# Two-layer hybrid encoder with gated FFNs, linear recurrence and decay attention

A Trainium2 kernel in Tile, and a series of changes to it. Each change is traced through the code, then its result is given.

Each of two layers runs a gated FFN, a mixer (causal convolution, gated recurrence and sixteen-head attention with forget gates) and a second FFN over 256 tokens of width 1024. Weights stream by DMA through three `raw` buffers; ACT and DVE split each piece into a high and a low `F32R` part in rings of seven, and TensorE forms three products per piece into PSUM. Transposes, evacuations and attention steps are Python generators ("chains"), which `hook` steps after each `visit` by a modelled clock and which `need` runs to their end. The instructions are emitted under `tc.manual_schedule()`, and Tile places the semaphores. `new_nat` keeps in `ring`, for each of the last four `nat` tiles, a list of the chains that read it, and finishes the oldest tile's chains before it hands out a fifth.

## The inputs

The reference program's inputs, by name, type and shape:

~~~text
x: float32 [1, 256, 1024]
g_ffn1: float32 [2, 1024]
w_up1: float32 [2, 1024, 5632]
w_down1: float32 [2, 2816, 1024]
g_mix: float32 [2, 1024]
w_in: float32 [2, 1024, 7184]
b_gate: float32 [2, 2048]
conv_w: float32 [2, 4, 1024]
conv_b: float32 [2, 1024]
w_a: float32 [2, 8, 128, 128]
b_a: float32 [2, 1024]
w_x: float32 [2, 8, 128, 128]
b_x: float32 [2, 1024]
lam: float32 [2, 1024]
g_q: float32 [2, 64]
g_k: float32 [2, 64]
b_forget: float32 [2, 16]
w_lru_out: float32 [2, 1024, 1024]
w_attn_out: float32 [2, 1024, 1024]
w_o: float32 [2, 1024, 1024]
g_ffn2: float32 [2, 1024]
w_up2: float32 [2, 1024, 5632]
w_down2: float32 [2, 2816, 1024]
~~~

## The kernel

This version passes the check below.

~~~python
from contextlib import ExitStack
import concourse.bass as bass
import concourse.tile as tile
from concourse import mybir
from concourse._compat import with_exitstack
from concourse.masks import make_identity
F32 = mybir.dt.float32
F32R = mybir.dt.float32r
AF = mybir.ActivationFunctionType
ALU = mybir.AluOpType
AX = mybir.AxisListType
P = 128
D = 1024
KD = D // P
T = 256
NT = T // P
L = 2
FF = 2816
H = 16
DH = 64
EPS = 1e-6
OFF_LX, OFF_LG, OFF_Q, OFF_K, OFF_V, OFF_F = 0, 1024, 2048, 3072, 4096, 5120
OFF_GA = OFF_F + H
OFF_GB = OFF_GA + D
BIG = 1e30
FMAX = 3.0e38
RING = 7
RAW = 3
NSLOT = 12
NNAT = 4
LEAD = 3
SLACK = 1.5
IDLE = 1.0
DEBUG = True
class Sched:
    def __init__(self):
        self.t = {"p": 0.0, "a": 0.0, "d": 0.0, "g": 0.0}
        self.chains = []
        self.pump = None
    def use(self, eng, cost, dep=0.0):
        self.t[eng] = max(self.t[eng], dep, 0.0 if eng == "p" else 0.0) + cost
        return self.t[eng]
    @property
    def now(self):
        return self.t["p"]
    def add(self, gen, first=0.0, bg=False):
        c = [first, gen, bg]
        self.chains.append(c)
        return c
    def step(self, c, force=False):
        try:
            r = next(c[1])
            if not isinstance(r, float):
                if force:
                    self.need(r)
                r = self.now
            c[0] = r
        except StopIteration:
            c[0] = None
            if c in self.chains:
                self.chains.remove(c)
    def busy(self):
        return max(self.t["a"], self.t["d"]) - self.now
    def hook(self):
        self.pump(LEAD)
        for bg in (False, True):
            for c in list(self.chains):
                if c[2] == bg and c[0] is not None and c[0] <= self.now and not (bg and self.busy() > SLACK):
                    self.step(c)
        if self.busy() < IDLE:
            self.pump(RING + 1)
    def need(self, c):
        while c[0] is not None:
            self.t["p"] = max(self.t["p"], c[0])
            self.step(c, True)
def act_c(n, ap=0):
    return 0.19 + 0.00083 * n + 0.09 * ap
def dve_c(n):
    return 0.10 + 0.00104 * n
@with_exitstack
def hybrid_encoder_kernel(
    ctx: ExitStack,
    tc: tile.TileContext,
    x_in, g_ffn1, w_up1, w_down1, g_mix, w_in, b_gate, conv_w, conv_b,
    w_a, b_a, w_x, b_x, lam, g_q, g_k, b_forget, w_lru_out, w_attn_out,
    w_o, g_ffn2, w_up2, w_down2, out,
):
    nc = tc.nc
    S = Sched()
    const = ctx.enter_context(tc.tile_pool(name="const", bufs=1))
    raw_p = ctx.enter_context(tc.tile_pool(name="raw", bufs=RAW))
    whi_p = ctx.enter_context(tc.tile_pool(name="whi", bufs=RING))
    wlo_p = ctx.enter_context(tc.tile_pool(name="wlo", bufs=RING))
    slot_p = ctx.enter_context(tc.tile_pool(name="slot", bufs=1))
    nat_p = ctx.enter_context(tc.tile_pool(name="nat", bufs=NNAT))
    tmp_p = ctx.enter_context(tc.tile_pool(name="tmp", bufs=3))
    att_p = ctx.enter_context(tc.tile_pool(name="att", bufs=2))
    sm_p = ctx.enter_context(tc.tile_pool(name="sm", bufs=2))
    ps_x = ctx.enter_context(tc.tile_pool(name="ps_x", bufs=2, space=bass.MemoryType.PSUM))
    ps_y = ctx.enter_context(tc.tile_pool(name="ps_y", bufs=2, space=bass.MemoryType.PSUM))
    ps_z = ctx.enter_context(tc.tile_pool(name="ps_z", bufs=4, space=bass.MemoryType.PSUM))
    cnt = [0]
    def nm(s):
        cnt[0] += 1
        return f"{s}_{cnt[0]}"
    def new(pool, shape, tag, dt=F32):
        return pool.tile(shape, dt, tag=tag, name=nm(tag))
    ring = []
    def new_nat(n=512):
        if len(ring) >= NNAT:
            for c in ring.pop(0):
                S.need(c)
        user = []
        ring.append(user)
        return new(nat_p, [P, n], "nat"), user
    def bank(pool, tag):
        return pool.tile([P, 512], F32, tag=tag, name=nm(tag))
    free_slots = list(range(NSLOT))
    def slot(shape, dt=F32):
        i = free_slots.pop(0)
        t = slot_p.tile(shape, dt, tag=f"s{i}", name=nm(f"s{i}"))
        return [t, i]
    def free(s):
        free_slots.append(s[1])
        s[0] = None
    def f32(ap):
        return ap.bitcast(F32)
    def bc(ap, n):
        return ap.unsqueeze(2).to_broadcast([ap.shape[0], ap.shape[1], n])
    hcs = []
    def plan(w, r0, c0, nk, ncol):
        hcs.append((w[r0:r0 + nk * P, c0:c0 + ncol].rearrange("(k p) n -> p k n", p=P), nk, ncol))
    def plan_block(w, c0, ncol=512):
        nk = 1024 // ncol
        for i in range(KD // nk):
            plan(w, i * nk * P, c0, nk, ncol)
    def plan_group(w, c0):
        for hf in range(2):
            plan_block(w, c0 + 512 * hf)
    CH = [(c * 512, min(512, FF - c * 512)) for c in range(6)]
    def plan_down(w, c):
        r0, n = CH[c]
        for hf in range(2):
            for i in range(n // 256):
                plan(w, r0 + 256 * i, hf * 512, 2, 512)
    def plan_ffn(wu, wd):
        for c, (f0, n) in enumerate(CH):
            plan_block(wu, f0, n)
            plan_block(wu, FF + f0, n)
            if c == 5:
                for hf in range(2):
                    for i in range(2):
                        plan(wd, CH[4][0] + 256 * i, hf * 512, 2, 512)
                    plan(wd, CH[5][0], hf * 512, 2, 512)
            elif c:
                plan_down(wd, c - 1)
    def plan_mix(l):
        wi = w_in[l]
        plan_group(wi, OFF_LG)
        plan_group(wi, OFF_LX)
        plan_group(wi, OFF_V)
        for hf in range(2):
            plan_block(wi, OFF_Q + 512 * hf)
            plan_block(wi, OFF_K + 512 * hf)
        plan_group(wi, OFF_GA)
        plan_group(wi, OFF_GB)
        plan_group(w_lru_out[l], 0)
        plan_group(w_attn_out[l], 0)
        plan_group(w_o[l], 0)
    for l in range(L):
        plan_ffn(w_up1[l], w_down1[l])
        plan_mix(l)
        plan_ffn(w_up2[l], w_down2[l])
    NHC = len(hcs)
    raws = {}
    ready = {}
    used = [0] * NHC
    nxt = {"dma": 0, "split": 0, "pos": 0}
    def emit_dma():
        i = nxt["dma"]
        if i >= NHC:
            return
        nxt["dma"] += 1
        src, nk, ncol = hcs[i]
        t = new(raw_p, [P, nk, ncol], "raw")
        nc.sync.dma_start(out=t, in_=src)
        raws[i] = t
    def emit_split():
        i = nxt["split"]
        nxt["split"] += 1
        src, nk, ncol = hcs[i]
        t = raws.pop(i)
        hi = new(whi_p, [P, nk, ncol], "whi", F32R)
        lo = new(wlo_p, [P, nk, ncol], "wlo", F32R)
        nc.scalar.copy(hi, t)
        a = S.use("a", act_c(1024), 0)
        nc.vector.tensor_tensor(out=lo, in0=t, in1=f32(hi), op=ALU.subtract)
        S.use("d", dve_c(1024), a)
        ready[i] = (hi, lo)
        emit_dma()
    def can_split():
        i = nxt["split"]
        return i < NHC and i in raws and (i < RING or used[i - RING] == NT)
    def pump(lead):
        if can_split() and nxt["split"] - nxt["pos"] <= lead:
            emit_split()
    S.pump = pump
    def get_hc(i):
        while nxt["split"] <= i:
            assert can_split()
            emit_split()
        nxt["pos"] = max(nxt["pos"], i)
        return ready[i]
    def visit(i, acc, lhs, k0, tok, first, last, fin=None):
        hi, lo = get_hc(i)
        _, nk, ncol = hcs[i]
        xh, xl = lhs
        ts = slice(tok * P, tok * P + P)
        for kk in range(nk):
            st, sp = first and kk == 0, last and kk == nk - 1
            nc.tensor.matmul(acc, lhsT=xh[:, k0 + kk, ts], rhs=hi[:, kk, :], start=st, stop=False)
            nc.tensor.matmul(acc, lhsT=xh[:, k0 + kk, ts], rhs=lo[:, kk, :], start=False, stop=False)
            nc.tensor.matmul(acc, lhsT=xl[:, k0 + kk, ts], rhs=hi[:, kk, :], start=False, stop=sp)
        S.use("p", nk * 3 * ncol / 2400.0)
        used[i] += 1
        if used[i] == NT:
            ready.pop(i)
        if fin is not None:
            fin()
        S.hook()
    hpos = [0]
    def take(n):
        i = hpos[0]
        hpos[0] += n
        return i
    def block(lhs, evac, pool, tag, ncol=512):
        nk = 1024 // ncol
        n = KD // nk
        i0 = take(n)
        for tok in range(NT):
            acc = bank(pool, tag)[:, :ncol]
            for i in range(n):
                visit(i0 + i, acc, lhs, i * nk, tok, i == 0, i == n - 1,
                      (lambda tok=tok, acc=acc: evac(tok, acc)) if i == n - 1 else None)
    ident = const.tile([P, P], F32, name="ident")
    upper = const.tile([P, P], F32, name="upper")
    ones = const.tile([P, P], F32, name="ones")
    posm = const.tile([P, 2 * P], F32, name="posm")
    selb = const.tile([P, H], F32, name="selb")
    sela = const.tile([P, H], F32, name="sela")
    addb = const.tile([P, 1], F32, name="addb")
    adda = const.tile([P, 1], F32, name="adda")
    mhalf = const.tile([P, 8], F32, name="mhalf")
    lft = const.tile([P, NT, P], F32, name="lft")
    NROW = 90
    rows_s = slot([NROW, L, P])
    rows = rows_s[0]
    cols = const.tile([P, L, NROW], F32, name="cols")
    gqm = const.tile([P, L], F32, name="gqm")
    g1row = const.tile([KD, P], F32, name="g1row")
    g1col = const.tile([P, KD], F32, name="g1col")
    bfb = const.tile([P, L, H], F32, name="bfb")
    xn = const.tile([P, NT, D], F32, name="xn")
    ssq = const.tile([P, NT, 2], F32, name="ssq")
    msum = const.tile([P, NT], F32, name="msum")
    rstd = const.tile([P, NT], F32, name="rstd")
    R_G1, R_GM, R_G2, R_CW, R_CB, R_BA, R_BX, R_LAM, R_GQ, R_GK = 0, 8, 16, 24, 56, 64, 72, 80, 88, 89
    def load_rows(l):
        for r0, src in ((R_G1, g_ffn1), (R_GM, g_mix), (R_G2, g_ffn2), (R_CB, conv_b),
                        (R_BA, b_a), (R_BX, b_x), (R_LAM, lam)):
            nc.gpsimd.dma_start(out=rows[r0:r0 + KD, l, :], in_=src[l].rearrange("(k p) -> k p", p=P))
        nc.gpsimd.dma_start(out=rows[R_CW:R_CW + 32, l, :], in_=conv_w[l].rearrange("w (k p) -> (w k) p", p=P))
        for r0, src in ((R_GQ, g_q), (R_GK, g_k)):
            for e in range(2):
                nc.gpsimd.dma_start(out=rows[r0:r0 + 1, l, e * DH:(e + 1) * DH], in_=src[l:l + 1, :])
        nc.gpsimd.dma_start(out=bfb[:, l, :], in_=b_forget[l].partition_broadcast(P))
    def prep_cols(l):
        ps = bank(ps_z, "z")
        nc.tensor.transpose(ps[:, :NROW], rows[:, l, :], ident[:NROW, :NROW])
        nc.vector.tensor_copy(cols[:, l, :], ps[:, :NROW])
        nc.vector.tensor_scalar(out=gqm[:, l:l + 1], in0=cols[:, l, R_GQ:R_GQ + 1], scalar1=-(DH ** -0.5),
                                scalar2=None, op0=ALU.mult)
    def load_x(tok, hf):
        nc.sync.dma_start(out=xn[:, tok, hf * 512:(hf + 1) * 512],
                          in_=x_in[0, tok * P:(tok + 1) * P, hf * 512:(hf + 1) * 512])
    def quad(src, dst_ps):
        for j in range(4):
            nc.tensor.transpose(dst_ps[:, j * P:(j + 1) * P], src[:, j * P:(j + 1) * P], ident)
        S.use("p", 0.24)
    def split_bank(t, hi, lo, dep):
        nc.scalar.copy(hi, t)
        a = S.use("a", act_c(512), dep)
        nc.vector.tensor_tensor(out=lo, in0=t, in1=f32(hi), op=ALU.subtract)
        return S.use("d", dve_c(512), a)
    def norm_sum(tok, hf):
        junk = new(tmp_p, [P, 512], "tmp")
        nc.scalar.activation(junk, xn[:, tok, hf * 512:(hf + 1) * 512], AF.Square,
                             accum_out=ssq[:, tok, hf:hf + 1])
        a = S.use("a", act_c(512, 1), 0)
        if hf == 1:
            ms = msum[:, tok:tok + 1]
            nc.vector.tensor_tensor(out=ms, in0=ssq[:, tok, 0:1], in1=ssq[:, tok, 1:2], op=ALU.add)
            S.use("d", 0.1, a)
            nc.vector.tensor_scalar(out=ms, in0=ms, scalar1=1.0 / D, scalar2=EPS, op0=ALU.mult, op1=ALU.add)
            S.use("d", 0.1, a)
            nc.gpsimd.tensor_tensor(out=rstd[:, tok:tok + 1], in0=ms, in1=mhalf[:, 0:1], op=ALU.pow)
    def xT_chain(tok, hf, gcol, xT, dep):
        yield dep
        ps = bank(ps_z, "z")
        quad(xn[:, tok, hf * 512:(hf + 1) * 512], ps)
        dep = S.now
        t = new(tmp_p, [P, 4, P], "tmp")
        nc.vector.tensor_tensor(out=t, in0=ps.rearrange("p (k t) -> p k t", k=4),
                                in1=bc(gcol[:, hf * 4:hf * 4 + 4], P), op=ALU.mult)
        dep = S.use("d", dve_c(512), dep)
        ks, ts = slice(hf * 4, hf * 4 + 4), slice(tok * P, (tok + 1) * P)
        split_bank(t, xT[0][0][:, ks, ts], xT[1][0][:, ks, ts], dep)
        norm_sum(tok, hf)
    def new_xT():
        return [slot([P, KD, T], F32R), slot([P, KD, T], F32R)]
    def x_update(tok, hf, acc, alpha, nxt_norm):
        xs = xn[:, tok, hf * 512:(hf + 1) * 512]
        nc.vector.scalar_tensor_tensor(out=xs, in0=acc, scalar=alpha, in1=xs, op0=ALU.mult, op1=ALU.add)
        dep = S.use("d", dve_c(512), S.now)
        if nxt_norm is None:
            nc.sync.dma_start(out=out[0, tok * P:(tok + 1) * P, hf * 512:(hf + 1) * 512], in_=xs)
            return
        gcol, xT, done = nxt_norm
        done.append(S.add(xT_chain(tok, hf, gcol, xT, dep), dep))
    def rs(tok):
        return rstd[:, tok:tok + 1]
    def ffn(xT, nxt_norm):
        lhs = (xT[0][0], xT[1][0])
        hT = {}
        hch = {}
        dacc = {}
        def h_chain(c, tok, h, dep):
            yield dep
            f0, n = CH[c]
            m = n // P
            ps = bank(ps_z, "z")
            for j in range(m):
                nc.tensor.transpose(ps[:, j * P:(j + 1) * P], h[:, j * P:(j + 1) * P], ident)
            S.use("p", 0.06 * m)
            v = ps.rearrange("p (k t) -> p k t", k=4)[:, :m, :]
            hi = hT[c][0][:, 0, :m, tok * P:(tok + 1) * P]
            lo = hT[c][0][:, 1, :m, tok * P:(tok + 1) * P]
            split_bank(v, hi, lo, S.now)
        def down(c, tok, hf, i0, last):
            f0, n = CH[c]
            m = n // 256
            if (tok, hf) not in dacc:
                dacc[tok, hf] = bank(ps_x, "x") if tok == 0 else bank(ps_y, "y")
            S.need(hch[c, tok])
            src = (hT[c][0][:, 0], hT[c][0][:, 1])
            for i in range(m):
                fin = None
                if last and i == m - 1:
                    fin = lambda: x_update(tok, hf, dacc[tok, hf], 0.5, nxt_norm)
                visit(i0 + i, dacc[tok, hf], src, 2 * i, tok, c == 0 and i == 0, last and i == m - 1, fin)
        for c, (f0, n) in enumerate(CH):
            hT[c] = slot([P, 2, 4, T], F32R)
            s, us = {}, {}
            def ev_g(tok, acc):
                s[tok], us[tok] = new_nat(n)
                nc.scalar.activation(s[tok], acc, AF.Silu, scale=rs(tok))
                S.use("a", act_c(n, 1), S.now)
            def ev_u(tok, acc):
                nc.vector.scalar_tensor_tensor(out=s[tok], in0=acc, scalar=rs(tok), in1=s[tok],
                                               op0=ALU.mult, op1=ALU.mult)
                dep = S.use("d", dve_c(n), max(S.now, S.t["a"]))
                hch[c, tok] = S.add(h_chain(c, tok, s[tok], dep), dep)
                us[tok].append(hch[c, tok])
            block(lhs, ev_g, ps_z, "z", n)
            block(lhs, ev_u, ps_z, "z", n)
            if 0 < c < 5:
                for hf in range(2):
                    i0 = take(2)
                    for tok in range(NT):
                        down(c - 1, tok, hf, i0, False)
                free(hT[c - 1])
        for s_ in xT:
            free(s_)
        i0 = take(6)
        for tok in range(NT):
            for hf in range(2):
                down(4, tok, hf, i0 + 3 * hf, False)
                down(5, tok, hf, i0 + 3 * hf + 2, True)
        free(hT[4])
        free(hT[5])
    fw = {}
    def load_mix_small(l):
        r = new(tmp_p, [P, KD, H], "tmp")
        nc.sync.dma_start(out=r, in_=w_in[l, :, OFF_F:OFF_F + H].rearrange("(k p) n -> p k n", p=P))
        hi = const.tile([P, KD, H], F32R, tag="fwh", name=nm("fwh"))
        lo = const.tile([P, KD, H], F32R, tag="fwl", name=nm("fwl"))
        nc.scalar.copy(hi, r)
        nc.vector.tensor_tensor(out=lo, in0=r, in1=f32(hi), op=ALU.subtract)
        fw[l] = (hi, lo)
    def logsig(dst, src, n):
        e = new(sm_p, [P, n], "ls_e")
        z = new(sm_p, [P, n], "ls_z")
        z2 = new(sm_p, [P, n], "ls_z2")
        p = new(sm_p, [P, n], "ls_p")
        v = nc.vector
        v.scalar_tensor_tensor(out=e, in0=src, scalar=-1.0, in1=src, op0=ALU.mult, op1=ALU.min)
        nc.scalar.activation(e, e, AF.Exp)
        v.tensor_scalar(out=z, in0=e, scalar1=2.0, scalar2=None, op0=ALU.add)
        v.reciprocal(z, z)
        v.tensor_tensor(out=z, in0=z, in1=e, op=ALU.mult)
        v.tensor_tensor(out=z2, in0=z, in1=z, op=ALU.mult)
        v.tensor_scalar(out=p, in0=z2, scalar1=1.0 / 15.0, scalar2=None, op0=ALU.mult)
        for m in (13, 11, 9, 7, 5, 3):
            v.scalar_tensor_tensor(out=p, in0=p, scalar=1.0 / m, in1=z2, op0=ALU.add, op1=ALU.mult)
        v.scalar_tensor_tensor(out=p, in0=p, scalar=1.0, in1=z, op0=ALU.add, op1=ALU.mult)
        v.tensor_scalar(out=z, in0=src, scalar1=0.0, scalar2=None, op0=ALU.min)
        v.scalar_tensor_tensor(out=dst, in0=p, scalar=-2.0, in1=z, op0=ALU.mult, op1=ALU.add)
        S.use("a", 0.3, S.now)
        S.use("d", 1.6, S.now)
    def mix(l, xT, nxt_norm):
        lhs = (xT[0][0], xT[1][0])
        col = lambda r, n=1: cols[:, l, r:r + n]
        todo = []
        dbg("mix")
        gT = slot([P, KD, T])
        def gT_chain(tok, hf, nat, dep):
            yield dep
            ps = bank(ps_z, "z")
            quad(nat, ps)
            nc.scalar.copy(gT[0][:, hf * 4:hf * 4 + 4, tok * P:(tok + 1) * P],
                           ps.rearrange("p (k t) -> p k t", k=4))
            S.use("a", act_c(512), S.now)
        for hf in range(2):
            def ev_lg(tok, acc):
                nat, us = new_nat()
                nc.scalar.activation(nat, acc, AF.Gelu_apprx_tanh, scale=rs(tok))
                dep = S.use("a", act_c(512, 1), S.now)
                us.append(S.add(gT_chain(tok, hf, nat, dep), dep))
                todo.extend(us)
            block(lhs, ev_lg, ps_x, "x")
        wax = slot([P, 2, KD, P])
        nc.sync.dma_start(out=wax[0][:, 0], in_=w_a[l].rearrange("n c d -> c n d"))
        nc.sync.dma_start(out=wax[0][:, 1], in_=w_x[l].rearrange("n c d -> c n d"))
        xr = slot([P, KD, T])
        ri = [slot([P, KD, T]), slot([P, KD, T])]
        conv_c = []
        lxn = {}
        def conv_chain(hf, nats, dep):
            yield dep
            for jj in range(2):
                ps = bank(ps_z, "z").rearrange("p (j t) -> p j t", j=2)
                for j in range(2):
                    for tok in range(NT):
                        c0 = (2 * jj + j) * P
                        nc.tensor.transpose(ps[:, j, tok * P:(tok + 1) * P], nats[tok][:, c0:c0 + P], ident)
                S.use("p", 0.24)
                for j in range(2):
                    n = hf * 4 + 2 * jj + j
                    z, y = ps[:, j, :], xr[0][:, n, :]
                    nc.scalar.activation(y, z, AF.Identity, scale=col(R_CW + 3 * 8 + n), bias=col(R_CB + n))
                    a = S.use("a", act_c(T, 2), S.now)
                    for s in (1, 2, 3):
                        nc.vector.scalar_tensor_tensor(
                            out=y[:, s:], in0=z[:, :T - s], scalar=col(R_CW + (3 - s) * 8 + n), in1=y[:, s:],
                            op0=ALU.mult, op1=ALU.add)
                        S.use("d", dve_c(T), a)
                yield S.now
        for hf in range(2):
            def ev_lx(tok, acc):
                nat, us = new_nat()
                nc.scalar.activation(nat, acc, AF.Copy, scale=rs(tok))
                dep = S.use("a", act_c(512, 1), S.now)
                lxn[hf, tok] = nat, us
                if tok == NT - 1:
                    conv_c.append(S.add(conv_chain(hf, (lxn[hf, 0][0], lxn[hf, 1][0]), dep), dep))
                    for t_ in range(NT):
                        lxn[hf, t_][1].append(conv_c[hf])
            block(lhs, ev_lx, ps_x, "x")
        dbg("f")
        lf = new(sm_p, [P, NT, H], "lf")
        fps = bank(ps_z, "z").rearrange("p (t n) -> p t n", n=256)
        for tok in range(NT):
            ts = slice(tok * P, (tok + 1) * P)
            i = 0
            for k in range(KD):
                for a_, b_ in ((0, 0), (0, 1), (1, 0)):
                    nc.tensor.matmul(fps[:, tok, :H], lhsT=lhs[a_][:, k, ts], rhs=fw[l][b_][:, k, :],
                                     start=(i == 0), stop=(i == 3 * KD - 1))
                    i += 1
            nc.vector.scalar_tensor_tensor(out=lf[:, tok, :], in0=fps[:, tok, :H], scalar=rs(tok),
                                           in1=bfb[:, l, :], op0=ALU.mult, op1=ALU.add)
            S.use("d", 0.15, S.now)
            S.use("p", 1.3)
        ghT = [None, None]
        cl = new(sm_p, [P, KD], "cl")
        ncl = new(sm_p, [P, KD], "ncl")
        cum = att_p.tile([P, T], F32R, tag="cum", name=nm("cum"), bufs=1)
        def lru_chain():
            for n in range(KD):
                if n in (0, 4):
                    S.need(conv_c[n // 4])
                    yield S.t["d"]
                ps = bank(ps_z, "z").rearrange("p (g t) -> p g t", g=2)
                for g in range(2):
                    nc.tensor.matmul(ps[:, g, :], lhsT=wax[0][:, g, n, :], rhs=xr[0][:, n, :], start=True, stop=True)
                S.use("p", 0.86)
                for g, rb in ((0, R_BA), (1, R_BX)):
                    nc.scalar.activation(ri[g][0][:, n, :], ps[:, g, :], AF.Sigmoid, bias=col(rb + n))
                    S.use("a", act_c(T, 1), S.now)
                yield S.now
            free(wax)
            th = slot([P, KD, T])
            ll = new(sm_p, [P, KD], "ll")
            logsig(ll, col(R_LAM, KD), KD)
            nc.vector.tensor_scalar(out=cl, in0=ll, scalar1=-8.0, scalar2=None, op0=ALU.mult)
            nc.vector.tensor_scalar(out=ncl, in0=ll, scalar1=8.0, scalar2=None, op0=ALU.mult)
            lfs = new(sm_p, [P, NT * H], "lfs")
            logsig(lfs, lf.rearrange("p t n -> p (t n)"), NT * H)
            for g in range(4):
                nc.vector.tensor_copy(lft[:, :, g * 32:g * 32 + H], lfs.rearrange("p (t n) -> p t n", n=H))
            dep = S.use("d", 0.4)
            yield S.now
            r, i_, t_ = ri[0][0], ri[1][0], th[0]
            for hf in range(2):
                ks = slice(hf * 4, hf * 4 + 4)
                nc.vector.tensor_tensor(out=i_[:, ks], in0=i_[:, ks], in1=xr[0][:, ks], op=ALU.mult)
                S.use("d", dve_c(1024))
                for n in range(hf * 4, hf * 4 + 4):
                    nc.scalar.activation(t_[:, n, :], r[:, n, :], AF.Tanh, scale=cl[:, n:n + 1])
                    nc.scalar.activation(r[:, n, :], r[:, n, :], AF.Exp, scale=ncl[:, n:n + 1])
                    S.use("a", 2 * act_c(T, 1), S.now)
                    if n % 2:
                        yield S.now
                if hf == 0:
                    ps = bank(ps_z, "z")
                    nc.tensor.matmul(ps[:, 0:P], lhsT=lft[:, 0, :], rhs=upper, start=True, stop=True)
                    nc.tensor.matmul(ps[:, P:T], lhsT=lft[:, 0, :], rhs=ones, start=True, stop=False)
                    nc.tensor.matmul(ps[:, P:T], lhsT=lft[:, 1, :], rhs=upper, start=False, stop=True)
                    S.use("p", 0.7)
                    hi = att_p.tile([P, T], F32R, tag="cumh", name=nm("cumh"), bufs=1)
                    nc.scalar.copy(hi, ps[:, :T])
                    a = S.use("a", act_c(T), S.now)
                    for q in range(4):
                        sl = slice(32 * q, 32 * q + 32)
                        if q % 2 == 0:
                            nc.vector.tensor_copy(cum[sl], f32(hi[sl]))
                        else:
                            nc.vector.tensor_tensor(out=cum[sl], in0=ps[sl, :T], in1=f32(hi[sl]), op=ALU.subtract)
                        S.use("d", dve_c(T), a)
                    yield S.now
            for hf in range(2):
                ks = slice(hf * 4, hf * 4 + 4)
                nc.vector.tensor_tensor(out=xr[0][:, ks], in0=r[:, ks], in1=r[:, ks], op=ALU.mult)
                S.use("d", dve_c(1024), S.t["a"])
                yield S.now
                nc.vector.scalar_tensor_tensor(out=t_[:, ks], in0=xr[0][:, ks], scalar=1.0, in1=t_[:, ks],
                                               op0=ALU.add, op1=ALU.mult)
                S.use("d", dve_c(1024))
                yield S.now
            nc.scalar.activation(t_, t_, AF.Sqrt)
            a = S.use("a", act_c(2048) + 1.3, S.t["d"])
            free(xr)
            yield S.now
            for hf in range(2):
                ks = slice(hf * 4, hf * 4 + 4)
                nc.vector.tensor_tensor(out=i_[:, ks], in0=i_[:, ks], in1=t_[:, ks], op=ALU.mult)
                S.use("d", dve_c(1024), a)
                yield S.now
                for n in range(hf * 4, hf * 4 + 4):
                    nc.vector.tensor_tensor_scan(t_[:, n, :], r[:, n, :], i_[:, n, :], 0.0, ALU.mult, ALU.add)
                    S.use("d", 0.6)
                yield S.now
            free(ri[0])
            free(ri[1])
            ghT[0], ghT[1] = slot([P, KD, T], F32R), slot([P, KD, T], F32R)
            for c in todo:
                S.need(c)
            for hf in range(2):
                ks = slice(hf * 4, hf * 4 + 4)
                nc.vector.tensor_tensor(out=gT[0][:, ks], in0=gT[0][:, ks], in1=t_[:, ks], op=ALU.mult)
                d = S.use("d", dve_c(1024))
                yield S.now
                nc.scalar.copy(ghT[0][0][:, ks], gT[0][:, ks])
                a = S.use("a", act_c(1024), d)
                nc.vector.tensor_tensor(out=ghT[1][0][:, ks], in0=gT[0][:, ks], in1=f32(ghT[0][0][:, ks]),
                                        op=ALU.subtract)
                S.use("d", dve_c(1024), a)
                yield S.now
            free(gT)
            free(th)
        lru = S.add(lru_chain(), S.now, bg=True)
        dbg("v")
        V = slot([P, NT, D])
        for hf in range(2):
            def ev_v(tok, acc):
                nc.scalar.activation(V[0][:, tok, hf * 512:(hf + 1) * 512], acc, AF.Copy, scale=rs(tok))
                S.use("a", act_c(512, 1), S.now)
            block(lhs, ev_v, ps_x, "x")
        qk = {}
        qk_c = {0: [], 1: []}
        def qk_chain(w, hf, tok, nat, sq, dep):
            rq = sm_p.tile([P, 8], F32, tag="rq", name=nm("rq"), bufs=4)
            nc.vector.tensor_reduce(out=rq, in_=sq.rearrange("p (h d) -> p h d", d=DH), axis=AX.X, op=ALU.add)
            d = S.use("d", dve_c(512), dep)
            nc.vector.tensor_scalar(out=rq, in0=rq, scalar1=1.0 / DH, scalar2=EPS, op0=ALU.mult, op1=ALU.add)
            d = S.use("d", 0.1)
            nc.gpsimd.tensor_tensor(out=rq, in0=rq, in1=mhalf, op=ALU.pow)
            yield d + 1.8
            n3 = nat.rearrange("p (h d) -> p h d", d=DH)
            nc.vector.tensor_tensor(out=n3, in0=n3, in1=bc(rq, DH), op=ALU.mult)
            d = S.use("d", dve_c(512), S.now)
            yield d
            ps = bank(ps_z, "z")
            quad(nat, ps)
            v = ps.rearrange("p (k t) -> p k t", k=4)
            gcol = gqm[:, l:l + 1] if w == 0 else col(R_GK)
            hi = qk[w][0][0][:, hf * 4:hf * 4 + 4, tok * P:(tok + 1) * P]
            lo = qk[w][1][0][:, hf * 4:hf * 4 + 4, tok * P:(tok + 1) * P]
            nc.scalar.activation(hi, v, AF.Copy, scale=gcol)
            a = S.use("a", act_c(512, 1), S.now)
            nc.vector.scalar_tensor_tensor(out=lo, in0=v, scalar=gcol, in1=f32(hi), op0=ALU.mult, op1=ALU.subtract)
            S.use("d", dve_c(512), a)
        sums = new(sm_p, [P, 2, H], "sums")
        OT = [None, None]
        obank = {}
        ot_c = []
        def ot_chain(hg, qb, ps):
            rd = new(sm_p, [P, 8], "rd")
            nc.vector.reciprocal(rd, sums[:, qb, hg * 8:hg * 8 + 8])
            nat, us = new_nat()
            us.append(ot_c[qb + 2 * hg])
            nc.vector.tensor_tensor(out=nat.rearrange("p (h d) -> p h d", d=DH),
                                    in0=ps.rearrange("p (h d) -> p h d", d=DH), in1=bc(rd, DH), op=ALU.mult)
            d = S.use("d", dve_c(512) + 0.15, S.now)
            yield d
            pz = bank(ps_z, "z")
            quad(nat, pz)
            ks, ts = slice(hg * 4, hg * 4 + 4), slice(qb * P, (qb + 1) * P)
            split_bank(pz.rearrange("p (k t) -> p k t", k=4), OT[0][0][:, ks, ts], OT[1][0][:, ks, ts], S.now)
        def head_chain(h):
            j, b = h // 2, slice((h % 2) * DH, (h % 2) * DH + DH)
            ah = new(att_p, [P, T], "ah", F32R)
            bh = new(att_p, [P, T], "bh", F32R)
            cf = f32(cum)
            nc.vector.tensor_scalar(out=ah, in0=cf, scalar1=sela[:, h:h + 1], scalar2=adda, op0=ALU.mult, op1=ALU.add)
            nc.vector.tensor_scalar(out=bh, in0=cf, scalar1=selb[:, h:h + 1], scalar2=addb, op0=ALU.mult, op1=ALU.add)
            d = S.use("d", 0.5)
            yield d
            ps = bank(ps_z, "z")
            for qb in range(2):
                nk = (qb + 1) * P
                o = ps[:, qb * P:qb * P + nk]
                qs = slice(qb * P, (qb + 1) * P)
                for i, (a_, b_) in enumerate(((0, 0), (0, 1), (1, 0))):
                    nc.tensor.matmul(o, lhsT=qk[0][a_][0][b, j, qs], rhs=qk[1][b_][0][b, j, :nk],
                                     start=(i == 0), stop=False)
                nc.tensor.matmul(o, lhsT=ah[:, qs], rhs=bh[:, :nk], start=False, stop=True)
            S.use("p", 0.75)
            pr = new(att_p, [P, 3 * P], "pr")
            mn = new(sm_p, [P, 2], "mn")
            for qb in range(2):
                nk = (qb + 1) * P
                o = slice(qb * P, qb * P + nk)
                nc.vector.tensor_tensor_reduce(out=pr[:, o], in0=ps[:, o], in1=posm[:, 2 * P - nk:], scale=1.0,
                                               scalar=FMAX, op0=ALU.add, op1=ALU.min, accum_out=mn[:, qb:qb + 1])
                d = S.use("d", dve_c(nk) + 0.1, S.now)
                nc.scalar.activation(pr[:, o], pr[:, o], AF.Exp, bias=mn[:, qb:qb + 1], scale=-1.0,
                                     accum_out=sums[:, qb, h:h + 1])
                a = S.use("a", act_c(nk, 2), d)
            yield a
            pz = bank(ps_z, "z")
            for i in range(3):
                nc.tensor.transpose(pz[:, i * P:(i + 1) * P], pr[:, i * P:(i + 1) * P], ident)
            S.use("p", 0.2)
            pt = new(att_p, [P, 3 * P], "pt")
            nc.scalar.copy(pt, pz[:, :3 * P])
            a = S.use("a", act_c(3 * P), S.now)
            yield a
            hg = h // 8
            for qb in range(2):
                if (hg, qb) not in obank:
                    obank[hg, qb] = bank(ps_y, "y")
                o = obank[hg, qb][:, (h % 8) * DH:(h % 8 + 1) * DH]
                for kb in range(qb + 1):
                    nc.tensor.matmul(o, lhsT=pt[:, (qb + kb) * P:(qb + kb + 1) * P], rhs=V[0][:, kb, h * DH:(h + 1) * DH],
                                     start=(kb == 0), stop=(kb == qb))
            S.use("p", 0.4)
            if h % 8 == 7:
                if OT[0] is None:
                    OT[0], OT[1] = slot([P, KD, T], F32R), slot([P, KD, T], F32R)
                for qb in range(2):
                    ot_c.append(S.add(ot_chain(hg, qb, obank[hg, qb]), S.now))
                    S.step(ot_c[-1])
        def att_chain():
            live = []
            for h in range(H):
                for c in qk_c[h // 8]:
                    S.need(c)
                yield S.t["d"]
                while len(live) >= 2:
                    if live[0][0] is None:
                        live.pop(0)
                    else:
                        yield live[0]
                c = S.add(head_chain(h), S.now, bg=True)
                live.append(c)
                yield S.now + 2.5
            for c in live:
                while c[0] is not None:
                    yield c
        att = None
        for w in range(2):
            qk[w] = (slot([P, KD, T], F32R), slot([P, KD, T], F32R))
        for hf in range(2):
            for w in range(2):
                def ev_qk(tok, acc):
                    nat, us = new_nat()
                    nc.scalar.activation(nat, acc, AF.Copy, scale=rs(tok))
                    S.use("a", act_c(512, 1), S.now)
                    sq = new(tmp_p, [P, 512], "tmp")
                    nc.scalar.activation(sq, acc, AF.Square, scale=rs(tok))
                    dep = S.use("a", act_c(512, 1), S.now)
                    c = S.add(qk_chain(w, hf, tok, nat, sq, dep), S.now)
                    qk_c[hf].append(c)
                    us.append(c)
                    S.step(c)
                block(lhs, ev_qk, ps_x, "x")
            dbg("qk%d" % hf)
            if hf == 0:
                S.need(lru)
                dbg("lru")
                att = S.add(att_chain(), S.now, bg=True)
        gates = []
        for gi in range(2):
            g = slot([P, NT, D])
            gates.append(g)
            for hf in range(2):
                c0 = gi * D + hf * 512
                bg = new(tmp_p, [P, 512], "tmp")
                nc.sync.dma_start(out=bg, in_=b_gate[l, c0:c0 + 512].partition_broadcast(P))
                def ev_gate(tok, acc):
                    nc.vector.scalar_tensor_tensor(out=g[0][:, tok, hf * 512:(hf + 1) * 512], in0=acc, scalar=rs(tok),
                                                   in1=bg, op0=ALU.mult, op1=ALU.add)
                    S.use("d", dve_c(512), S.now)
                block(lhs, ev_gate, ps_x, "x")
        for s_ in xT:
            free(s_)
        dbg("gB")
        S.need(att)
        dbg("att")
        for c in ot_c:
            S.need(c)
        for w in range(2):
            free(qk[w][0])
            free(qk[w][1])
        free(V)
        for gi in range(2):
            for tok in range(NT):
                nc.scalar.activation(gates[gi][0][:, tok, :], gates[gi][0][:, tok, :], AF.Sigmoid)
                S.use("a", act_c(1024), S.now)
        gA, gB = gates[0][0], gates[1][0]
        for hf in range(2):
            def ev_lo(tok, acc):
                sl = gA[:, tok, hf * 512:(hf + 1) * 512]
                nc.vector.tensor_tensor(out=sl, in0=acc, in1=sl, op=ALU.mult)
                S.use("d", dve_c(512), S.now)
            block((ghT[0][0], ghT[1][0]), ev_lo, ps_x, "x")
        free(ghT[0])
        free(ghT[1])
        dbg("lo")
        mT = [slot([P, KD, T], F32R), slot([P, KD, T], F32R)]
        m_c = {0: [], 1: []}
        def m_chain(tok, hf, m, dep):
            yield dep
            ps = bank(ps_z, "z")
            quad(m, ps)
            ks, ts = slice(hf * 4, hf * 4 + 4), slice(tok * P, (tok + 1) * P)
            split_bank(ps.rearrange("p (k t) -> p k t", k=4), mT[0][0][:, ks, ts], mT[1][0][:, ks, ts], S.now)
        for hf in range(2):
            def ev_ao(tok, acc):
                sl = slice(hf * 512, (hf + 1) * 512)
                m = gB[:, tok, sl]
                nc.vector.tensor_tensor(out=m, in0=acc, in1=m, op=ALU.mult)
                S.use("d", dve_c(512), S.now)
                nc.vector.tensor_tensor(out=m, in0=m, in1=gA[:, tok, sl], op=ALU.add)
                dep = S.use("d", dve_c(512), S.now)
                m_c[tok].append(S.add(m_chain(tok, hf, m, dep), dep))
            block((OT[0][0], OT[1][0]), ev_ao, ps_x, "x")
        free(OT[0])
        free(OT[1])
        return mT, gates, m_c
    def mix_out(mT, gates, m_c, nxt_norm):
        lhs = (mT[0][0], mT[1][0])
        for hf in range(2):
            i0 = take(4)
            for tok in range(NT):
                acc = bank(ps_x, "x")
                for i in range(4):
                    if hf == 0 and i == 2 * (i // 2):
                        S.need(m_c[tok][i // 2])
                    visit(i0 + i, acc, lhs, 2 * i, tok, i == 0, i == 3,
                          (lambda: x_update(tok, hf, acc, 1.0, nxt_norm)) if i == 3 else None)
        for s_ in mT + gates:
            free(s_)
    class Norm:
        def __init__(self, gcol):
            self.gcol, self.xT, self.done = gcol, new_xT(), []
        def args(self):
            return (self.gcol, self.xT, self.done)
        def finish(self):
            for c in self.done:
                S.need(c)
            return self.xT
    def dbg(s_):
        if DEBUG:
            print("DBG", s_, {k: round(v, 1) for k, v in S.t.items()}, "lead", nxt["split"] - nxt["pos"], len(S.chains))
    def program():
        load_x(0, 0)
        load_x(0, 1)
        nc.gpsimd.dma_start(out=g1row, in_=g_ffn1[0].rearrange("(k p) -> k p", p=P))
        make_identity(nc, ident)
        load_x(1, 0)
        load_x(1, 1)
        for _ in range(RAW):
            emit_dma()
        nc.vector.memset(mhalf, -0.5)
        for l in range(L):
            load_rows(l)
        nc.gpsimd.memset(ones, 1.0)
        nc.gpsimd.affine_select(out=upper, in_=ones, pattern=[[1, P]], compare_op=ALU.is_ge, fill=0.0,
                                base=0, channel_multiplier=-1)
        nc.gpsimd.memset(posm, 0.0)
        nc.gpsimd.affine_select(out=posm[:, P:], in_=posm[:, P:], pattern=[[-1, P]], compare_op=ALU.is_ge, fill=BIG,
                                base=0, channel_multiplier=1)
        nc.gpsimd.memset(lft, 0.0)
        nc.gpsimd.memset(adda, 1.0)
        nc.gpsimd.memset(adda[64:128], 0.0)
        nc.gpsimd.memset(addb, 0.0)
        nc.gpsimd.memset(addb[64:128], 1.0)
        nc.vector.tensor_tensor(out=selb, in0=ident[:, 0:H], in1=ident[:, 32:32 + H], op=ALU.add)
        nc.vector.scalar_tensor_tensor(out=sela, in0=ident[:, 64:64 + H], scalar=-1.0, in1=ident[:, 96:96 + H],
                                       op0=ALU.mult, op1=ALU.subtract)
        ps = bank(ps_z, "z")
        nc.tensor.transpose(ps[:, :KD], g1row, ident[:KD, :KD])
        nc.vector.tensor_copy(g1col, ps[:, :KD])
        nrm = Norm(g1col)
        for tok in range(NT):
            for hf in range(2):
                for _ in xT_chain(tok, hf, g1col, nrm.xT, 0):
                    pass
        for l in range(L):
            xT = nrm.finish()
            nrm = None
            nx = NormLater(cols[:, l, R_GM:R_GM + KD])
            ffn_l(xT, nx, l, 0)
            xT = nx.finish()
            nx = NormLater(cols[:, l, R_G2:R_G2 + KD])
            mo = mix(l, xT, None)
            mix_out(*mo, nx)
            xT = nx.finish()
            nx = NormLater(cols[:, l + 1, R_G1:R_G1 + KD]) if l + 1 < L else None
            ffn_l(xT, nx, l, 1)
            nrm = nx
    class NormLater(Norm):
        def __init__(self, gcol):
            self.gcol, self.xT, self.done = gcol, None, []
        def __iter__(self):
            if self.xT is None:
                self.xT = new_xT()
            return iter((self.gcol, self.xT, self.done))
    prepped = []
    def ffn_l(xT, nx, l, which):
        if which == 0:
            if l == 0:
                for ll in range(L):
                    prep_cols(ll)
                free(rows_s)
            load_mix_small(l)
        ffn(xT, nx)
    with tc.manual_schedule():
        program()
_INS = ['x', 'g_ffn1', 'w_up1', 'w_down1', 'g_mix', 'w_in', 'b_gate', 'conv_w', 'conv_b', 'w_a', 'b_a', 'w_x',
        'b_x', 'lam', 'g_q', 'g_k', 'b_forget', 'w_lru_out', 'w_attn_out', 'w_o', 'g_ffn2', 'w_up2', 'w_down2']
_OUTS = [((1, 256, 1024), 'float32')]
def kernel(**inputs):
    import numpy as _np
    import concourse.bacc as _bacc
    import concourse.tile as _tile
    from concourse import mybir as _mybir
    from concourse.bass_utils import run_bass_kernel_spmd as _run
    nc = _bacc.Bacc("TRN2", target_bir_lowering=False, num_devices=1)
    arrays, args = {}, []
    for name in _INS:
        a = _np.ascontiguousarray(inputs[name])
        arrays[f"in_{name}_dram"] = a
        args.append(nc.dram_tensor(f"in_{name}_dram", a.shape, _mybir.dt.from_np(a.dtype), kind="ExternalInput").ap())
    for i, (shape, dtype) in enumerate(_OUTS):
        dt = _mybir.dt.from_np(_np.dtype(dtype))
        args.append(nc.dram_tensor(f"out_{i}_dram", shape, dt, kind="ExternalOutput").ap())
    with _tile.TileContext(nc) as tc:
        hybrid_encoder_kernel(tc, *args)
    r = _run(nc, [arrays], core_ids=[0])
    return r.results[0]["out_0_dram"]
~~~

## The check

Each version is built for the chip and then run in the instruction-level simulator with its race detector on. The run must end, and the outputs must be finite and agree with the reference within bounds. A version can fail by a data race (a PSUM bank conflict among them), a semaphore race, a deadlock, NaN or inf, wrong values, a read of memory that it has not written, or a refusal by the build. The simulator fills memory that was never written with NaN and refuses most reads of bytes that still belong to an earlier tile. Tile gives a tile its slot at its first write; tiles of one tag take their slots in the order in which the code first writes them, while other ready work may be reordered; a deadlock over slots is found when the kernel is built.

## Change 1, to the kernel above

This one passes the check and is taken as given; some later changes start from it.

~~~diff
--- before.py
+++ after.py
@@ -28,10 +28,6 @@
 RAW = 3
 NSLOT = 12
 NNAT = 4
-LEAD = 3
-SLACK = 1.5
-IDLE = 1.0
-DEBUG = True
 class Sched:
     def __init__(self):
         self.t = {"p": 0.0, "a": 0.0, "d": 0.0, "g": 0.0}
@@ -59,19 +55,16 @@
             c[0] = None
             if c in self.chains:
                 self.chains.remove(c)
-    def busy(self):
-        return max(self.t["a"], self.t["d"]) - self.now
     def hook(self):
-        self.pump(LEAD)
-        for bg in (False, True):
-            for c in list(self.chains):
-                if c[2] == bg and c[0] is not None and c[0] <= self.now and not (bg and self.busy() > SLACK):
-                    self.step(c)
-        if self.busy() < IDLE:
-            self.pump(RING + 1)
+        self.pump()
+        for c in list(self.chains):
+            if c[0] is None or c[0] > self.now:
+                continue
+            if c[2] and max(self.t["a"], self.t["d"]) > self.now + 1.5:
+                continue
+            self.step(c)
     def need(self, c):
         while c[0] is not None:
-            self.t["p"] = max(self.t["p"], c[0])
             self.step(c, True)
 def act_c(n, ap=0):
     return 0.19 + 0.00083 * n + 0.09 * ap
@@ -201,8 +194,11 @@
     def can_split():
         i = nxt["split"]
         return i < NHC and i in raws and (i < RING or used[i - RING] == NT)
-    def pump(lead):
-        if can_split() and nxt["split"] - nxt["pos"] <= lead:
+    def pump():
+        if not can_split():
+            return
+        lead = nxt["split"] - nxt["pos"]
+        if lead <= 2 or max(S.t["a"], S.t["d"]) < S.now + 2.0:
             emit_split()
     S.pump = pump
     def get_hc(i):
@@ -421,7 +417,6 @@
         lhs = (xT[0][0], xT[1][0])
         col = lambda r, n=1: cols[:, l, r:r + n]
         todo = []
-        dbg("mix")
         gT = slot([P, KD, T])
         def gT_chain(tok, hf, nat, dep):
             yield dep
@@ -476,7 +471,6 @@
                     for t_ in range(NT):
                         lxn[hf, t_][1].append(conv_c[hf])
             block(lhs, ev_lx, ps_x, "x")
-        dbg("f")
         lf = new(sm_p, [P, NT, H], "lf")
         fps = bank(ps_z, "z").rearrange("p (t n) -> p t n", n=256)
         for tok in range(NT):
@@ -589,7 +583,6 @@
             free(gT)
             free(th)
         lru = S.add(lru_chain(), S.now, bg=True)
-        dbg("v")
         V = slot([P, NT, D])
         for hf in range(2):
             def ev_v(tok, acc):
@@ -725,10 +718,8 @@
                     us.append(c)
                     S.step(c)
                 block(lhs, ev_qk, ps_x, "x")
-            dbg("qk%d" % hf)
             if hf == 0:
                 S.need(lru)
-                dbg("lru")
                 att = S.add(att_chain(), S.now, bg=True)
         gates = []
         for gi in range(2):
@@ -745,9 +736,7 @@
                 block(lhs, ev_gate, ps_x, "x")
         for s_ in xT:
             free(s_)
-        dbg("gB")
         S.need(att)
-        dbg("att")
         for c in ot_c:
             S.need(c)
         for w in range(2):
@@ -767,7 +756,6 @@
             block((ghT[0][0], ghT[1][0]), ev_lo, ps_x, "x")
         free(ghT[0])
         free(ghT[1])
-        dbg("lo")
         mT = [slot([P, KD, T], F32R), slot([P, KD, T], F32R)]
         m_c = {0: [], 1: []}
         def m_chain(tok, hf, m, dep):
@@ -811,9 +799,6 @@
             for c in self.done:
                 S.need(c)
             return self.xT
-    def dbg(s_):
-        if DEBUG:
-            print("DBG", s_, {k: round(v, 1) for k, v in S.t.items()}, "lead", nxt["split"] - nxt["pos"], len(S.chains))
     def program():
         load_x(0, 0)
         load_x(0, 1)
~~~

## Change 2, on top of change 1

~~~diff
--- before.py
+++ after.py
@@ -427,11 +427,10 @@
             S.use("a", act_c(512), S.now)
         for hf in range(2):
             def ev_lg(tok, acc):
-                nat, us = new_nat()
+                nat = new(nat_p, [P, 512], "nat")
                 nc.scalar.activation(nat, acc, AF.Gelu_apprx_tanh, scale=rs(tok))
                 dep = S.use("a", act_c(512, 1), S.now)
-                us.append(S.add(gT_chain(tok, hf, nat, dep), dep))
-                todo.extend(us)
+                todo.append(S.add(gT_chain(tok, hf, nat, dep), dep))
             block(lhs, ev_lg, ps_x, "x")
         wax = slot([P, 2, KD, P])
         nc.sync.dma_start(out=wax[0][:, 0], in_=w_a[l].rearrange("n c d -> c n d"))
@@ -462,14 +461,12 @@
                 yield S.now
         for hf in range(2):
             def ev_lx(tok, acc):
-                nat, us = new_nat()
+                nat = new(nat_p, [P, 512], "nat")
                 nc.scalar.activation(nat, acc, AF.Copy, scale=rs(tok))
                 dep = S.use("a", act_c(512, 1), S.now)
-                lxn[hf, tok] = nat, us
+                lxn[hf, tok] = nat
                 if tok == NT - 1:
-                    conv_c.append(S.add(conv_chain(hf, (lxn[hf, 0][0], lxn[hf, 1][0]), dep), dep))
-                    for t_ in range(NT):
-                        lxn[hf, t_][1].append(conv_c[hf])
+                    conv_c.append(S.add(conv_chain(hf, (lxn[hf, 0], lxn[hf, 1]), dep), dep))
             block(lhs, ev_lx, ps_x, "x")
         lf = new(sm_p, [P, NT, H], "lf")
         fps = bank(ps_z, "z").rearrange("p (t n) -> p t n", n=256)
~~~

The change takes the `nat` tiles of `ev_lg` and `ev_lx` straight from `nat_p`, without entering them or their chains in `ring`. Two things are to be checked: whether each `gT_chain` has emitted its transposes before an `ev_lx` write needs that tile's slot, and whether both `conv_chain` instances have read their tiles before `ev_qk`, through `new_nat`, writes into those slots.

`ev_lg` writes four tiles, at visits 4, 8, 12 and 16 of `mix`, and `ev_lx` four, at visits 20, 24, 28 and 32. With four slots, each `ev_lx` write takes the slot written sixteen visits earlier. `gT_chain` needs two steps, the first only returning `dep`. `fin` precedes `S.hook`, so sixteen hooks lie between, and `t["p"]` gains 17.9 by the fifteenth. A hook issues at most one split, 1.04 on ACT and 1.17 on DVE against 1.28 per visit, and past a lead of two only with both clocks within 2.0. The four `xT_chain`s before `mix` add some 8. `dep` therefore falls due in time, and each `quad(nat, ps)` comes first.

`ring` still holds the last four `ffn` entries, so the first four `ev_qk` calls drain no `conv_chain`. `conv_c[0]` is added at visit 24 and its first slot is taken at visit 52; for `conv_c[1]` the visits are 32 and 60. Twenty-eight visits add 35.8, and the `fps` loop 2.6. Three steps emit all transposes. Eight unlisted tiles are two full rounds, so `ring` matches the slots again from the fifth `ev_qk` tile.

Verdict: it passes the check.

Result: the version passed the check.

## Change 3, to the kernel above

~~~diff
--- before.py
+++ after.py
@@ -589,7 +589,6 @@
             free(gT)
             free(th)
         lru = S.add(lru_chain(), S.now, bg=True)
-        dbg("v")
         V = slot([P, NT, D])
         for hf in range(2):
             def ev_v(tok, acc):
@@ -627,8 +626,7 @@
         def ot_chain(hg, qb, ps):
             rd = new(sm_p, [P, 8], "rd")
             nc.vector.reciprocal(rd, sums[:, qb, hg * 8:hg * 8 + 8])
-            nat, us = new_nat()
-            us.append(ot_c[qb + 2 * hg])
+            nat = new(nat_p, [P, 512], "nat")
             nc.vector.tensor_tensor(out=nat.rearrange("p (h d) -> p h d", d=DH),
                                     in0=ps.rearrange("p (h d) -> p h d", d=DH), in1=bc(rd, DH), op=ALU.mult)
             d = S.use("d", dve_c(512) + 0.15, S.now)
~~~

The change makes `ot_chain` allocate its `nat` tile directly from `nat_p`, outside `ring`, and removes one debug print. Two things are to be checked: whether every `qk_chain` has emitted its last use of a `nat` tile before `ot_chain` writes into that slot, and whether `ot_chain` has emitted its `quad` before a later `new_nat` user writes into the slot `ot_chain` held.

The first two `ot_chain`s are created in the fourth step of `head_chain(7)`. `hook` steps a chain once, and `att_chain` spends at least two steps per head, `yield S.t["d"]` and `yield S.now + 2.5`, so head 7 is added in its sixteenth step at the earliest. The second pair of `ev_qk` blocks has sixteen visits, and its last `fin` precedes the sixteenth hook, so all four chains of `qk_c[1]` exist by then. The next `att_chain` step, for `h` = 8, opens with `S.need` on each of them. It is due two visits later, while head 7 needs four hooks for its four steps; it precedes head 7 in `chains`, and the same `busy()` gate applies to both. Under `S.need(att)`, head 7 is forced only from `h` = 9. Every `qk_chain` has therefore passed its `quad(nat, ps)` before `ot_chain` writes.

The four `ot_chain` tiles take the four slots of the second `ev_qk` round. The next writer of a `nat` tile is `ev_g` in the following `ffn`. Before `mix` returns, `S.need(att)` ends all sixteen heads, and `for c in ot_c:` with `S.need(c)` runs each chain through `quad(nat, pz)`. The entries left in `ring` name finished chains.

Verdict: it passes the check.

Result: the version passed the check.

## Change 4, to the kernel above

~~~diff
--- before.py
+++ after.py
@@ -370,7 +370,6 @@
                                                op0=ALU.mult, op1=ALU.mult)
                 dep = S.use("d", dve_c(n), max(S.now, S.t["a"]))
                 hch[c, tok] = S.add(h_chain(c, tok, s[tok], dep), dep)
-                us[tok].append(hch[c, tok])
             block(lhs, ev_g, ps_z, "z", n)
             block(lhs, ev_u, ps_z, "z", n)
             if 0 < c < 5:
@@ -421,7 +420,6 @@
         lhs = (xT[0][0], xT[1][0])
         col = lambda r, n=1: cols[:, l, r:r + n]
         todo = []
-        dbg("mix")
         gT = slot([P, KD, T])
         def gT_chain(tok, hf, nat, dep):
             yield dep
~~~

The change stops recording `h_chain` as the user of its `nat` tile in `ring`, so `new_nat` no longer drains that chain, and removes one debug print. Two things are to be checked: whether `down` forces each `h_chain` before `ev_g` two chunks later writes the same `nat` slot, and whether the last two chunks' `h_chain` transposes are emitted before the following `new_nat` users reuse their slots.

Each chunk writes two `nat` tiles, one per `tok`, and the pool has four slots, so chunk c + 2 takes over the pair of chunk c. The last reads of a pair are the transposes of `h` in `h_chain`. In iterations 1 to 4 the loop calls `down(c - 1, tok, hf, i0, False)` for both tokens after both blocks, and `down` runs `S.need(hch[c, tok])`, which steps the chain until it ends. The chains of chunks 0, 1, 2 and 3 thus end no later than iterations 1, 2, 3 and 4, while `ev_g` takes their slots in iterations 2, 3, 4 and 5. The order holds without any entry in `us`.

Iteration 5 calls no `down`. After the loop, `down(4, ...)` and `down(5, ...)` run for both tokens, so the remaining four chains end before `ffn` returns. The following `new_nat` user is `ev_lg`, or `ev_g` of the next layer's `ffn`; both start later. `new_nat` still appends one entry per tile, so `ring` stays aligned with the slots for the chains that `mix` records. `dbg("mix")` only prints.

Verdict: it passes the check.

Result: the version passed the check.

## Change 5, on top of change 1

~~~diff
--- before.py
+++ after.py
@@ -356,9 +356,9 @@
                 visit(i0 + i, dacc[tok, hf], src, 2 * i, tok, c == 0 and i == 0, last and i == m - 1, fin)
         for c, (f0, n) in enumerate(CH):
             hT[c] = slot([P, 2, 4, T], F32R)
-            s, us = {}, {}
+            s = {}
             def ev_g(tok, acc):
-                s[tok], us[tok] = new_nat(n)
+                s[tok] = new(nat_p, [P, n], "nat")
                 nc.scalar.activation(s[tok], acc, AF.Silu, scale=rs(tok))
                 S.use("a", act_c(n, 1), S.now)
             def ev_u(tok, acc):
@@ -366,7 +366,6 @@
                                                op0=ALU.mult, op1=ALU.mult)
                 dep = S.use("d", dve_c(n), max(S.now, S.t["a"]))
                 hch[c, tok] = S.add(h_chain(c, tok, s[tok], dep), dep)
-                us[tok].append(hch[c, tok])
             block(lhs, ev_g, ps_z, "z", n)
             block(lhs, ev_u, ps_z, "z", n)
             if 0 < c < 5:
~~~

The change makes `ev_g` in `ffn` allocate its `nat` tile directly from `nat_p`, and drops the `us` lists that tied those tiles to `h_chain`. Two things are to be checked: whether every `nat` tile left by `ot_chain` has been read before `ev_g` takes its slot, and whether each `h_chain` emits its transposes before the `ev_g` two chunks later writes that slot.

`ot_chain` reads its `nat` tile last in `quad(nat, pz)`. Heads 7 and 15 each create two such chains, four in all, one per slot. `mix` runs `S.need(att)`, which ends all sixteen heads, and then `for c in ot_c:` with `S.need(c)`, which steps each chain to its end. No later line of `mix` or `mix_out` allocates a `nat` tile, and `ffn` follows both. All four slots have had their last read emitted before `ev_g` writes, with no drain through `ring`.

Inside `ffn`, two tiles per chunk over four slots make chunk c + 2 the successor of chunk c. In iterations 1 to 4, `down(c - 1, ...)` begins with `S.need(hch[c, tok])` for both tokens, so the chains of chunks 0 to 3 end no later than iterations 1 to 4, one iteration before `ev_g` needs their slots. Chunks 4 and 5 are finished by the calls of `down` after the loop. The twelve unlisted tiles are three full rounds, and `ring` meanwhile is empty or names only finished chains, so `ev_lg` finds four slots fully read and its own entries line up with the slots again.

Verdict: it passes the check.

Result: the version passed the check.
